# A change to a kernel

A Trainium2 kernel in raw Bass. Each change is traced through the code before it is run; then its result is given, and at the end why.

## The inputs

From the reference program:

~~~python
D_MODEL = 1024
BATCH = 1
SEQ = 256
DEPTH = 1
N_MIXERS = 4
RMS_EPS = 1e-6
N_MOD = 6
SB_HEADS = 16
SB_HEAD_DIM = D_MODEL // SB_HEADS
SB_QBLOCK = 128
GLA_HEADS = 4
GLA_DK = D_MODEL // (2 * GLA_HEADS)
GLA_DV = D_MODEL // GLA_HEADS
GLA_GATE_RANK = 16
GLA_GATE_TAU = 16.0
GLA_CHUNK = 64
GLA_IN = 2 * GLA_HEADS * GLA_DK + 2 * GLA_HEADS * GLA_DV + GLA_GATE_RANK
CONV_WIDTH = 3
DIL_PATTERNS = ((128, 1), (512, 4), (2048, 16))
DIL_GROUPS = len(DIL_PATTERNS)
DIL_HEADS = 8
DIL_HEAD_DIM = 64
DIL_QBLOCK = 128
MOE_GROUPS = 4
MOE_PER_GROUP = 8
MOE_EXPERTS = MOE_GROUPS * MOE_PER_GROUP
MOE_TOPK = 2
MOE_D_FF = D_MODEL // 2
MOE_BLOCK = 128
N_SB = (DEPTH + 3) // N_MIXERS
N_GLA = (DEPTH + 2) // N_MIXERS
N_CONV = (DEPTH + 1) // N_MIXERS
N_DIL = DEPTH // N_MIXERS
DEPTH_2 = 2
HEAD_DIM = 64
Q_BLOCK = 128
NEG_INF = -1e30
A_HEADS = 8
A_LATENT = 256
IDX_HEADS = 8
IDX_DIM = 64
TOPK_MAX = 256
B_HEADS = 4
C_HEADS = 16
REL_BUCKETS = 32
REL_MAX_DIST = 128
PEER_HEADS = 8
def setup_inputs(seed=0):
    out = dict(first_inputs(seed))
    for name, value in second_inputs(seed + 1).items():
        if name != "x":
            out[name + "_2"] = value
    return out
def setup_inputs(seed=0):
    import zlib
    import numpy as np
    out = dict(_drawn_inputs(seed))
    spreads = {}
    factors = {'ada_b': 3.432,
     'norm_g': 3.775,
     'moe_b_grp': 8.0,
     'moe_b_exp': 8.0,
     'norm_mix_2': 5.2,
     'norm_ffn_2': 4.685,
     'norm_final_2': 2.81,
     'a_kv_norm_2': 8.0,
     'b_subln_2': 8.0}
    for name, (base, spread) in spreads.items():
        noise = np.random.default_rng([zlib.crc32(name.encode()), seed]).standard_normal(out[name].shape)
        drawn = base * np.exp(spread * noise) if base else spread * noise
        out[name] = __import__('jax').numpy.asarray(drawn.astype(out[name].dtype))
    for name, factor in factors.items():
        out[name] = (out[name] * factor).astype(out[name].dtype)
    return out
~~~

## The kernel

This version passes the check below. Parts that the changes do not touch are left out, as marked.

~~~python
import math
from contextlib import ExitStack
import concourse.bass as bass
from concourse import mybir
F32 = mybir.dt.float32
BF16 = mybir.dt.bfloat16
U32 = mybir.dt.uint32
I32 = mybir.dt.int32
ALU = mybir.AluOpType
ACT = mybir.ActivationFunctionType
AX_X = mybir.AxisListType.X
P = 128
D = 1024
KC = D // P
T = 256
NT = T // P
HALF = D // 2
# ... lines 18 to 46 left out
RING = 8
BODY = 32
BATCH = 2
UNIT = 32
# ... lines 51 to 73 left out
def rel_bucket_ranges():
# ... lines 75 to 81 left out
    return [(b, bucket.index(b), T - 1 - bucket[::-1].index(b)) for b in sorted(set(bucket))]
def two_block_kernel(nc, I, out):
    with ExitStack() as ctx:
# ... lines 85 to 88 left out
        ps = ctx.enter_context(nc.psum_tensor("psum", [P, 8, HALF], F32))
# ... lines 90 to 101 left out
        before = sb("before", [P, P])
# ... lines 103 to 107 left out
        c_silu = sb("c_silu", [P, 2 * KC])
# ... lines 109 to 121 left out
        def view(at, *shape, dt=F32):
            n = math.prod(shape)
            words = n if dt != BF16 else n // 2
            assert at + words <= AREA, (at, shape)
            v = area[:, at:at + words]
# ... lines 127 to 135 left out
        wring = [view(4096 + 4096 * ((i + 1) % 3), KC, HALF) for i in range(3)]
# ... lines 137 to 140 left out
        AT = 24576
        vec_raw = view(2048, 2, P)
        THIRD = 2 * D
        PIECES = 9 * KC
        BY_STAGE = {"mix1": (0, 4 * KC), "even": (4 * KC, 7 * KC), "odd": (7 * KC, 9 * KC)}
        ada_acc = {"mix1": [view(AT + THIRD * i, THIRD) for i in range(2)]}
        ada_ring = {"mix1": [view(AT + THIRD * (2 + i), THIRD) for i in range(8)]}
# ... lines 148 to 153 stand in the diff
            turns = i // len(ada_ring[stage]) + 1
            for other, (first, last) in BY_STAGE.items():
                if last <= BY_STAGE[stage][0]:
                    turns += len(range(slot, last - first, len(ada_ring[other]))) if slot < len(ada_ring[other]) else 0
            return turns
# ... lines 159 to 161 left out
        x_done = sem("x_done")
        row_loaded = sem("row_loaded")
        ada_loaded = [sem(f"ada_loaded{i}") for i in range(8)]
        ada_direct = sem("ada_direct")
        ada_rows = sem("ada_rows")
        ada_row_out = sem("ada_row_out")
        ada_used = sem("ada_used")
        c_ready = sem("c_ready")
        ada_sums = sem("ada_sums")
        mod_made = sem("mod_made")
# ... lines 172 to 182 left out
        x_parts = sem("x_parts")
# ... lines 184 to 209 left out
        def group(stage, w, kind, src, dst, scale=1.0, by="act", beside=None):
# ... lines 211 to 218 left out
        def sb_groups():
            w = I["sb_w_in"][0]
            for g in range(4):
                group("mix1", w[:, g * HALF:(g + 1) * HALF], "F", hT, qkT[:, 4 * g:4 * g + 4, :], SCALE if g < 2 else 1.0)
            for g in range(2):
                group("mix1", w[:, (4 + g) * HALF:(5 + g) * HALF], "T", hT, v_tok[:, :, g * HALF:(g + 1) * HALF])
            for g in range(2):
                group("mix1", I["sb_w_out"][0][:, g * HALF:(g + 1) * HALF], "T", oT, g, by="residual")
        def even_groups():
# ... lines 228 to 239 left out
            for g in range(2):
                group("even", I["even_w_out_2"][0][:, g * HALF:(g + 1) * HALF], "T", oT, g, by="residual")
        def odd_groups():
            w = I["odd_w_in_2"][0]
            group("odd", w[:, 3072:3088], "C", hT, None, by="dve")
            for g in (0, 2, 1, 3):
                group("odd", w[:, g * HALF:(g + 1) * HALF], "F", hT, qkT[:, 4 * g:4 * g + 4, :], SCALE if g < 2 else 1.0)
            for g in range(2):
                group("odd", w[:, (4 + g) * HALF:(5 + g) * HALF], "T", hT, v_tok[:, :, g * HALF:(g + 1) * HALF])
            for g in range(2):
                group("odd", I["odd_w_out_2"][0][:, g * HALF:(g + 1) * HALF], "T", oT, g, by="residual")
        def peer_groups(layer):
            w = I["peer_w_q_2"][layer]
            for g in range(4):
                group(f"peer{layer}", w[:, g * HALF:(g + 1) * HALF], "F", hT, qkT[:, 4 * g:4 * g + 4, :])
# ... lines 255 to 263 left out
        def x_updates(stage):
            return {"mix1": 0, "moe": 1, "fin1": 2, "even": 3, "peer0": 4, "odd": 5, "peer1": 6, "all": 7}[stage]
# ... lines 266 to 361 left out
        ada_ring["odd"] = [view(30720 + THIRD * i, THIRD) for i in range(3)]
# ... lines 363 to 367 left out
        second_pT = [view(3072 + HALF * i, 2, 2 * P) for i in range(2)]
# ... lines 369 to 371 left out
        WEIGH_SECOND = (4, 3)
        PAIRS_OF = MAPS // 2
# ... lines 374 to 384 left out
        HP = 2 * PEER_HEADS
        GQ = HP // 4
# ... lines 387 to 419 left out
        def keys_at(L, i, t):
            return KEY_PARTS * L + KEY_ORDER[L].index((i, t)) + 2
        def keys_ahead(L, i, t):
            return next((a for a in KEY_ORDER[L][KEY_ORDER[L].index((i, t)) - 1::-1] if a[1] == t), None) if (i, t) != (0, 0) else None
# ... lines 424 to 429 left out
        ADA = [(I["ada_w"][0], 0), (I["ada_w_2"][0], KC), (I["ada_w_2"][1], KC)]
        BIAS_AT = [(0, 64), (1, 0), (1, 48)]
# ... lines 432 to 448 left out
        OUT_OF = {"moe": "mix1", "peer0": "even", "peer1": "odd"}
# ... lines 450 to 462 left out
        ROW_TURN = {"mix1": 1, "moe": 2, "even": 3, "peer0": 4, "odd": 5, "peer1": 6}
        @block.sync
        def _(sp):
            def load_gain_row(vector):
                sp.dma_start(gain_row[:, :], vector.rearrange("(a n) -> a n", a=1).broadcast_to([P, D])).then_inc(named("gain_row_loaded"), 16)
            def load_piece(n):
# ... lines 469 to 478 stand in the diff
                sp.dma_start(ring[i % len(ring)], w[k * P:(k + 1) * P, third % 3 * THIRD:(third % 3 + 1) * THIRD]
                             ).then_inc(ada_loaded[i % len(ring)], 16)
            def load_mixer(stage, first, pieces, begun=0):
                n = first
                for i, (j, g) in enumerate(groups_of(stage)):
                    if i >= begun:
                        load_group(j, g)
                    for _ in range(pieces[i]):
                        load_piece(n)
                        n += 1
            def load_group(n, g):
# ... lines 490 to 494 left out
                slot = wring[n % 3]
                if g["kind"] == "I":
                    sp.dma_start(slot[:, 0:nk, 0:64], w[:, :, 0:64]).then_inc(w_loaded[n % 3], 16)
                    sp.dma_start(slot[:, 0:nk, 64:128], w).then_inc(w_loaded[n % 3], 16)
                elif g["kind"] == "W":
                    sp.dma_start(slot[:, 0:nk, 0:cols], w).then_inc(w_loaded[n % 3], 16)
                    sp.dma_start(slot[:, 0:nk, cols:cols + IDX_HEADS], g["beside"].rearrange("(k p) n -> p k n", p=P),
                                 allow_slow_non_contiguous=True).then_inc(w_loaded[n % 3], 16)
                else:
                    sp.dma_start(slot[:, 0:nk, 0:cols], w).then_inc(w_loaded[n % 3], 16)
# ... lines 505 to 507 left out
            def load_vectors(vectors, loaded):
                for vector, half, at in vectors:
                    rows = vector.shape[0] // P
                    sp.dma_start(vec_raw[at:at + rows, half, :], vector.rearrange("(k p) -> k p", p=P)).then_inc(loaded, 16)
# ... lines 512 to 519 left out
            load_mixer("mix1", KC, [3, 3, 3, 4, 4, 7, 0, 0])
            sp.wait_ge(named("rel_made"), 1)
            for part, cols in ((rel_near, slice(0, T)), (rel_far, slice(T, MAPW))):
                width = cols.stop - cols.start
                sp.dma_start(rel_rows_d[:, :, cols], part[0:REL_HEADS, 0:width].unsqueeze(1).broadcast_to([REL_HEADS, P, width])
# ... lines 525 to 559 left out
            sp.wait_ge(x_done, x_updates("moe"))
# ... lines 561 to 567 left out
            load_gu(EXPERT_BUFS - 1)
            load_down(EXPERT_BUFS - 1)
            load_pass(0)
            load_gain_row(I["final_g"])
# ... lines 572 to 578 stand in the diff
                         allow_slow_non_contiguous=True).then_inc(named("even_vec_loaded"), 16)
            sp.dma_start(subln_raw, I["b_subln_2"][0].rearrange("(p a) -> p a", a=1)).then_inc(named("even_vec_loaded"), 16)
            sp.wait_ge(named("rel_stored"), 32)
            rows = rel_rows_d.tensor
            sp.dma_start(rel_maps[:, :, P:MAPW], bass.AP(rows, P - 1, [[MAPW - 1, P], [P * MAPW, REL_HEADS], [1, T]])
# ... lines 584 to 590 stand in the diff
                    load_group(n, g)
                    if i == 0:
                        sp.wait_ge(named("pair_added"), PAIRS_OF * (L + 1))
                        sp.dma_start(keys_raw[:, :, :], I["peer_sub_keys_2"][L].rearrange("a n d -> n a d")
# ... lines 595 to 597 left out
            piece = BY_STAGE["odd"][0]
            for i, (n, g) in enumerate(groups_of("odd")):
                load_group(n, g)
                if i == 2:
                    sp.wait_ge(x_done, x_updates("odd"))
                    sp.dma_start(forget_col[0:C_HEADS, :], I["odd_b_forget_2"][0].rearrange("(h a) -> h a", a=1)).then_inc(named("forget_loaded"), 16)
                if i == 3:
# ... lines 605 to 607 left out
                    for cols, width in ((slice(P, MAPW), T), (slice(0, P), P)):
                        sp.dma_start(forget_maps[:, :, cols], forget_rows_d[:, 0:width].unsqueeze(0).broadcast_to([P, C_HEADS, width])
# ... lines 610 to 617 left out
            for t in range(NT):
                for half in range(2):
                    cols = slice(half * HALF, (half + 1) * HALF)
# ... lines 621 to 624 left out
        def _(pool):
# ... lines 626 to 649 left out
            for b, first, last in rel_bucket_ranges():
                step(pool.tensor_copy(rel_near[0:REL_HEADS, T - 1 - last:T - first],
                                      rel_heads[0:REL_HEADS, b:b + 1].broadcast_to([REL_HEADS, last - first + 1])))
# ... lines 653 to 658 left out
            for p in range(DSA_HEADS // 2):
                maps = rel_maps[:, 2 * p:2 * p + 2, :]
                pool.tensor_tensor(maps, maps, idx_mask.unsqueeze(1).broadcast_to([P, 2, MAPW]), ALU.add
                                   ).then_inc(named("maps_masked"), 1)
            def peer(stage):
                L = layer_of(stage)
# ... lines 665 to 678 left out
        def _(act):
            step = stepper(act, act_step)
            def roots(stage):
                n = x_updates(stage)
# ... lines 683 to 685 left out
                for i in range(2):
                    if n:
                        act.wait_ge(x_parts, 2 * (n - 1) + i + 1)
# ... lines 689 to 694 left out
            def norm(stage):
                roots(stage)
                n, a, v = NORM[stage]
                act.wait_ge(named("rstd_done"), x_updates(stage) + 1)
# ... lines 699 to 702 left out
            def close_roots(stage):
# ... lines 704 to 707 left out
                if stage in NORM:
                    act.wait_ge(rstd_first, i + 1)
                    act.activation(xn[:, 0, HALF:D], x[:, 0, HALF:D], ACT.Copy, scale=rstd[:, 0:1]).then_inc(xn_high, 1)
# ... lines 711 to 717 left out
            def close_norm(stage):
                close_roots(stage)
                act.wait_ge(named("rstd_done"), x_updates(stage) + 1)
                act.activation(xn[:, 1, HALF:D], x[:, 1, HALF:D], ACT.Copy, scale=rstd[:, 1:2]).then_inc(xn_high, 1)
# ... lines 722 to 736 left out
            def norm_first(stage):
# ... lines 738 to 744 left out
                act.activation(xn[:, 0, HALF:D], x[:, 0, HALF:D], ACT.Copy, scale=rstd[:, 0:1]).then_inc(xn_high, 1)
# ... lines 746 to 757 left out
            def norm_first_between(stage):
# ... lines 759 to 766 left out
                act.activation(xn[:, 0, HALF:D], x[:, 0, HALF:D], ACT.Copy, scale=rstd[:, 0:1]).then_inc(xn_high, 1)
# ... lines 768 to 773 left out
            def norm_second(stage):
# ... lines 775 to 779 left out
                act.activation(xn[:, 1, HALF:D], x[:, 1, HALF:D], ACT.Copy, scale=rstd[:, 1:2]).then_inc(xn_high, 1)
# ... lines 781 to 802 left out
            act.activation(c_silu[:, :], ps[:, 6, 0:2 * KC], ACT.Silu).then_inc(c_ready, 1)
# ... lines 804 to 830 left out
            take_row("mix1", 4)
# ... lines 832 to 850 left out
            for b in range(4):
                act.wait_ge(named("ht_psum"), b + 1)
                act.activation(h_tok[:, b // 2, (b % 2) * HALF:(b % 2 + 1) * HALF], ps[:, b, :],
# ... lines 854 to 865 left out
            roots("fin1")
# ... lines 867 to 925 left out
            for i in range(4):
                idx_relus(2 * i)
                idx_relus(2 * i + 1)
                take(*even[3 + i])
# ... lines 930 to 936 stand in the diff
                split = stage == "peer1"
                groups_here = groups_of(stage)
                if split:
# ... lines 940 to 944 left out
                def copy_tok(b):
                    act.wait_ge(named("ht_psum"), 4 * (L + 1) + b + 1)
                    bank = 4 + b if b < 2 else 2 * (groups_here[1][0] % 2) + b - 2
                    act.activation(h_tok[:, b // 2, (b % 2) * HALF:(b % 2 + 1) * HALF], ps[:, bank, :],
# ... lines 949 to 980 left out
                if split:
# ... lines 982 to 987 left out
                    act.wait_ge(var_done, x_updates(stage) + 1)
# ... lines 989 to 1009 left out
                for b in range(T // BATCH):
                    u, at = b * BATCH // UNIT + 1, b * BATCH % UNIT
                    if u < UNITS and at == EXP_AT:
# ... lines 1013 to 1018 left out
                    if (b + 1) * BATCH == OPEN_AT:
                        act.wait_ge(x_parts, 2 * x_updates(stage) + 1)
                        act.activation(xn[:, 0, :], x[:, 0, :], ACT.Square, accum_out=ssq[:, 0, 0:1]).then_inc(ssq_first, 1)
                    if split and b == 0:
                        act.wait_ge(named("rstd_done"), x_updates(stage) + 1)
                        act.activation(xn[:, 1, HALF:D], x[:, 1, HALF:D], ACT.Copy, scale=rstd[:, 1:2]).then_inc(xn_high, 1)
# ... lines 1025 to 1057 left out
            def odd_exps(p):
                act.wait_ge(named("pair_maxed"), PAIR_BASE["odd"] + p + 1)
                for side in range(2):
                    for t in range(NT):
                        part = both_tiles(forget_maps[:, 2 * p + side, :], t)
                        at = 2 * side + t
# ... lines 1064 to 1097 left out
        def _(pe):
            def project(n, g, pauses={}):
# ... lines 1100 to 1115 left out
                elif g["kind"] in "TW":
                    cols += IDX_HEADS if g["kind"] == "W" else 0
                    for t in range(NT):
                        for k in range(nk):
                            before_row(k)
                            last = pe.matmul(ps[:, b + t, 0:cols], src[:, k, t * P:(t + 1) * P], w[:, k, 0:cols],
                                             start=(k == 0), stop=(k == nk - 1), skip_group_check=bool(pauses))
# ... lines 1123 to 1134 left out
            def odd_scores(p):
                pe.wait_ge(named("pair_added"), PAIR_BASE["odd"] + p)
                pe.wait_ge(proj_out, groups_of("odd")[2 if p < PAIRS_OF // 2 else 4][0] + 1)
                for side in range(2):
                    q, k = map_q(2 * p + side)
                    pe.matmul(ps[:, 4 + side, 0:P], q[:, 0:P], k[:, 0:P], start=True, stop=False, skip_group_check=True)
                for side in range(2):
                    q, k = map_q(2 * p + side)
                    last = pe.matmul(ps[:, 4 + side, P:MAPW], q[:, P:T], k[:, 0:T], start=False, stop=True, skip_group_check=True)
# ... lines 1144 to 1149 left out
            def weigh_first(q):
                pe.wait_ge(named("turned_out"), FIRST_AT + q + 1)
                for h in range(4 * q, 4 * q + 4):
                    lo, p = HEAD * (h % 2), h // 2
                    last = pe.matmul(ps[lo:lo + HEAD, WEIGH_FIRST[p // 4], p % 4 * P:(p % 4 + 1) * P], v_tok[:, 0, h * HEAD:(h + 1) * HEAD],
                                     first_pT[:, h, :], start=True, stop=True, skip_group_check=True)
# ... lines 1156 to 1163 left out
            def weigh_second(p):
                pe.wait_ge(named("turned_out"), SECOND_AT + p + 1)
                bank, at = WEIGH_SECOND[p // 4], p % 4 * P
                for c in range(2):
                    for side in range(2):
                        lo, h = HEAD * side, 2 * p + side
                        last = pe.matmul(ps[lo:lo + HEAD, bank, at:at + P], v_tok[:, c, h * HEAD:(h + 1) * HEAD],
                                         second_pT[p % 2][:, side, c * P:(c + 1) * P], start=(c == 0), stop=(c == 1), skip_group_check=True)
# ... lines 1172 to 1181 left out
            def out_products(n, g, t, ks, first=0, final=KC - 1):
                for k in ks:
                    last = pe.matmul(ps[:, out_bank(n, t), :], oT[:, k, t * P:(t + 1) * P], wring[n % 3][:, k, :],
                                     start=(k == first), stop=(k == final), skip_group_check=True)
# ... lines 1186 to 1220 left out
                pe.wait_ge(hT_low, 2 * (NORM[stage][0] + 1))
                high_rows.append(2 * (NORM[stage][0] + 1))
            def before_row(k):
# ... lines 1224 to 1241 stand in the diff
                                     start=True, stop=True, skip_group_check=True)
                last.then_inc(ada_rows, 1)
            def turn_row(n):
                pe.wait_ge(ada_row_out, n + 1)
                for j in range(4):
                    last = pe.transpose(ps[:, 7, j * P:(j + 1) * P], ada_row[:, j * P:(j + 1) * P], ident[:, :])
                last.then_inc(ada_sums, 1)
            def make_row(stage, bank):
                _, a, v = NORM[stage]
                v += 2
                pe.wait_ge(mod_made, 3 * a + v // 2 + 1)
                for k in range(KC):
                    last = pe.matmul(ps[:, bank + k // 4, k % 4 * P:(k % 4 + 1) * P], mod_cols[:, a, v, k:k + 1].broadcast_to([P, P]),
# ... lines 1255 to 1263 left out
            transpose_norm("mix1")
            pe.wait_ge(c_ready, 1)
            for n in range(KC):
                spread_piece(n)
            turn_row(0)
            hT_made("mix1")
            for i, (n, g) in enumerate(groups_of("mix1")[:-2]):
                project(n, g)
                if i in (2, 4):
                    sum_third(i // 2)
                if i in (3, 5):
                    turn_row(i // 2)
            pe.wait_ge(proj_out, 6)
            def stick_scores(p):
# ... lines 1278 to 1280 left out
                for side in range(2):
                    q, k = map_q(2 * p + side)
                    pe.matmul(ps[:, r + side, 0:T], k[:, 0:P], q, start=True, stop=False, skip_group_check=True)
                for side in range(2):
                    q, k = map_q(2 * p + side)
                    pe.matmul(ps[:, r + side, T:MAPW], k[:, P:T], q[:, P:T], start=False, stop=False, skip_group_check=True)
                for side in range(2):
                    last = pe.matmul(diag_blocks(ps[:, r + side, 0:MAPW]), ident_16[:, :],
                                     ahead_add[:, :].unsqueeze(1).broadcast_to([P, 2, P]),
                                     start=False, stop=False, skip_group_check=True)
                last.then_inc(score_done, 1)
            def stick_sums(p):
# ... lines 1293 to 1295 left out
                for side in range(2):
                    z = ps[:, r + side, :]
                    pe.matmul(z[:, 0:T], neg_tri[:, :], keep[:, side, 0:T], start=False, stop=False, skip_group_check=True)
                    pe.matmul(z[:, T:MAPW], neg_tri[:, :], keep[:, side, T:MAPW], start=False, stop=False, skip_group_check=True)
                for side in range(2):
                    last = pe.matmul(ps[:, r + side, P:T], neg_ones[:, :], keep[:, side, T:MAPW], start=False, stop=True,
                                     skip_group_check=True)
                last.then_inc(named("stick_sum"), 1)
            def stick_values(p):
                pe.wait_ge(named("stick_exp"), p + 1)
                if p == 1:
                    pe.wait_ge(mod_made, 4)
# ... lines 1308 to 1311 left out
                for side in range(2):
                    lo = HEAD * side
                    pe.matmul(o[lo:lo + HEAD, :], v_tok[:, 0, (2 * p + side) * HEAD:(2 * p + side + 1) * HEAD],
                              a[:, side, 0:T], start=True, stop=False, skip_group_check=True)
                for side in range(2):
                    lo = HEAD * side
                    last = pe.matmul(o[lo:lo + HEAD, P:T], v_tok[:, 1, (2 * p + side) * HEAD:(2 * p + side + 1) * HEAD],
                                     a[:, side, T:MAPW], start=False, stop=True, skip_group_check=True)
                last.then_inc(av_done, 1)
            for i in range(PAIRS_OF + 2):
# ... lines 1322 to 1325 left out
                if i == 0:
                    sum_third(3)
                if i == 1:
                    turn_row(3)
                if i >= 2:
                    stick_values(i - 2)
            make_row("mix1", 4)
            pe.wait_ge(av_out, PAIRS_OF)
            project_out("moe")
            out_products(*groups_of("mix1")[-1], 1, range(KC)).then_inc(proj_done, 1)
            def moe_pass(p):
# ... lines 1337 to 1372 left out
                def down(e):
# ... lines 1374 to 1376 left out
                    for f in range(FF // P):
                        for q in range(QUAD):
                            last = pe.matmul(ps[SLOTS * q:SLOTS * (q + 1), 6 + b, 0:DQ], turned_act[b][:, SLOTS * f:SLOTS * (f + 1)],
                                             moe_dn[e % EXPERT_BUFS][:, f, q * DQ:(q + 1) * DQ],
                                             start=(f == 0), stop=(f == FF // P - 1), skip_group_check=True)
                    last.then_inc(named("y_done"), 1)
                def combine(e, first):
# ... lines 1384 to 1386 left out
                    for t in range(NT):
                        for q in range(QUAD):
                            rows = slice(SLOTS * q, SLOTS * (q + 1))
                            last = pe.matmul(ps[:, q, t * DQ:(t + 1) * DQ], turned_comb[b][rows, t, :], y_e[b][rows, :],
                                             start=(first and t == 0), stop=True, skip_group_check=True)
# ... lines 1392 to 1438 left out
            def softmax_attention(stage):
                base, order = PAIR_BASE[stage], PAIR_ORDER[stage]
                def scores(i):
# ... lines 1442 to 1444 left out
                    for side in range(2):
                        q, k = map_q(2 * p + side)
                        pe.matmul(ps[:, 4 + side, 0:P], q[:, 0:P], k[:, 0:P], start=True, stop=False, skip_group_check=True)
                    for side in range(2):
                        q, k = map_q(2 * p + side)
                        last = pe.matmul(ps[:, 4 + side, P:MAPW], q[:, P:T], k[:, 0:T], start=False, stop=True, skip_group_check=True)
# ... lines 1451 to 1460 left out
                def weigh(i):
# ... lines 1462 to 1464 left out
                    if is_diff(stage, p):
# ... lines 1466 to 1468 left out
                        pe.matmul(o, v[:, 0, :], pT[:, 0, 0:T], start=True, stop=False, skip_group_check=True)
                        pe.matmul(o[:, P:T], v[:, 1, :], pT[:, 0, T:MAPW], start=False, stop=True,
                                  skip_group_check=True).then_inc(named("pair_weighed"), 1)
# ... lines 1472 to 1474 left out
                    for side in range(2):
                        lo = HEAD * side
                        pe.matmul(ps[lo:lo + HEAD, 6, 0:T], v_tok[:, 0, (2 * p + side) * HEAD:(2 * p + side + 1) * HEAD],
                                  pT[:, side, 0:T], start=True, stop=False, skip_group_check=True)
                    for side in range(2):
                        lo = HEAD * side
                        last = pe.matmul(ps[lo:lo + HEAD, 6, P:T], v_tok[:, 1, (2 * p + side) * HEAD:(2 * p + side + 1) * HEAD],
                                         pT[:, side, T:MAPW], start=False, stop=True, skip_group_check=True)
                    last.then_inc(named("pair_weighed"), 1)
                for i in range(PAIRS_OF + 3):
                    if i < PAIRS_OF:
                        scores(i)
                    if 2 <= i < PAIRS_OF + 2:
                        turn(i - 2)
# ... lines 1489 to 1495 stand in the diff
                        last.then_inc(named("diff_pe"), 1)
                    if stage == "even" and i == PAIRS_OF:
                        pe.wait_ge(named("diff_act"), 3)
                        for h in range(DIFF_HEADS):
                            last = pe.matmul(ps[:, 2 + h // 2, h % 2 * T:(h % 2 + 1) * T], ident[:, 32 * h:32 * h + 1].broadcast_to([P, P]),
                                             diff_std, start=True, stop=True, skip_group_check=True)
                        last.then_inc(named("diff_pe"), 1)
                    if stage == "even" and i == PAIRS_OF + 1:
                        pe.wait_ge(named("diff_dve"), 1)
                        project_first("even", (4,))
                    if stage == "even" and i == PAIRS_OF + 2:
# ... lines 1507 to 1512 stand in the diff
                        project_first("even", (7, 1, 2))
            transpose_norm("even")
            hT_made("even")
# ... lines 1516 to 1524 left out
            def idx_scores(h):
# ... lines 1526 to 1530 left out
                pe.matmul(z[:, 0:P], q[:, 0:P], k[:, 0:P], start=True, stop=False, skip_group_check=True)
                pe.matmul(z[:, P:MAPW], q[:, P:T], k[:, 0:T], start=False, stop=True, skip_group_check=True).then_inc(score_done, 1)
            pe.wait_ge(proj_out, even[2][0] + 1)
            for i in range(4):
                idx_scores(2 * i)
                idx_scores(2 * i + 1)
                project(*even[3 + i])
                if i in (0, 2):
                    sum_third(4 + i // 2)
                if i in (1, 3):
# ... lines 1541 to 1551 stand in the diff
            pe.wait_ge(named("pair_out"), DSA_HEADS // 2)
            project_first("even", (3,))
            project_second("peer0")
            def peer(stage):
                L = layer_of(stage)
# ... lines 1557 to 1594 left out
                def project_step(i, at):
                    n, g = groups_here[i]
                    b = 2 * (n % 2)
                    if at == 0:
                        pe.wait_ge(w_loaded[n % 3], w_turns(n))
                        pe.wait_ge(proj_out, n - 1)
                    f, k = at // KC, at % KC
                    last = pe.matmul(ps[:, b + f // 2, (f % 2) * T:(f % 2 + 1) * T], wring[n % 3][:, k, f * P:(f + 1) * P],
                                     hT[:, k, :], start=(k == 0), stop=(k == KC - 1), skip_group_check=True)
                    if at == 4 * KC - 1:
                        last.then_inc(proj_done, 1)
                def tile_products(i, t, f, ks):
                    n, _ = groups_here[i]
                    at = f % 2 * T + t * P
                    for k in ks:
                        last = pe.matmul(ps[:, 2 * (n % 2) + f // 2, at:at + P], wring[n % 3][:, k, f * P:(f + 1) * P],
                                         hT[:, k, t * P:(t + 1) * P], start=(k == 0), stop=(k == KC - 1), skip_group_check=True)
# ... lines 1612 to 1747 left out
            pe.wait_ge(mod_made, 9)
# ... lines 1749 to 1761 left out
        def _(dve):
            step = stepper(dve, dve_step)
            def rms(stage):
                n = x_updates(stage)
# ... lines 1766 to 1782 left out
            def norm(stage):
# ... lines 1784 to 1788 left out
                if not n:
                    copy_row(0)
                    dve.wait_ge(named("vec_ready"), 1)
                    take_third(0)
# ... lines 1793 to 1795 left out
            def residual_part(stage, half, t):
                n, g = groups_of(OUT_OF[stage])[half - 2]
                cols = slice(half * HALF, (half + 1) * HALF)
# ... lines 1799 to 1809 left out
            def norm_tile(stage, t, sums_made, var_made, std_made, rstd_made, n):
# ... lines 1811 to 1816 left out
                dve.tensor_scalar(xn[:, t, 0:HALF], x[:, t, 0:HALF], rstd[:, t:t + 1], None, ALU.mult).then_inc(xn_low, 1)
# ... lines 1818 to 1826 left out
            def second_tile(stage, other=False):
# ... lines 1828 to 1831 left out
                dve.sem_inc(x_parts, 2)
                dve.sem_inc(x_done, 1)
                norm_tile(stage, 1, ssq_done, var_done, std_done, named("rstd_done"), x_updates(stage))
            def ada_pieces(first, last):
                for n in range(first, last):
                    stage, i = ada_stage(n)
                    ring = ada_ring[stage]
                    third, k = n // KC, n % KC
                    slot = i % len(ring)
                    dve.wait_ge(ada_loaded[slot], 16 * ada_turns(n))
                    acc = ada_acc[stage][third % 2]
                    c = c_silu[:, ADA[third // 3][1] + k:ADA[third // 3][1] + k + 1]
                    if k == 0:
                        if third >= 3:
                            dve.wait_ge(ada_rows, third - 1)
# ... lines 1847 to 1853 stand in the diff
            def take_third(n):
                dve.wait_ge(ada_sums, n + 1)
                half, at = BIAS_AT[n // 3]
                at += 16 * (n % 3)
                turned = ps[:, 7, :].rearrange("p (j g r) -> p g j r", j=4, g=4)[:, :, :, 0]
                dve.tensor_tensor(mod_cols[:, n // 3, 2 * (n % 3):2 * (n % 3) + 2, :].rearrange("p v (h j) -> p (v h) j", j=4),
                                  turned, vec_cols[:, half, at:at + 16].rearrange("p (g j) -> p g j", j=4), ALU.add).then_inc(mod_made, 1)
                dve.wait_ge(mod_made, n + 1)
            dve.wait_ge(consts_made, 1)
            dve.wait_ge(c_ready, 1)
            norm("mix1")
            ada_pieces(KC, KC + 12)
            copy_row(1)
            ada_pieces(KC + 12, KC + 16)
            take_third(1)
            ada_pieces(KC + 16, KC + 19)
            copy_row(2)
            ada_pieces(KC + 19, 4 * KC)
            take_third(2)
            copy_row(3)
# ... lines 1874 to 1881 left out
            for i in range(PAIRS_OF + 2):
                if i < PAIRS_OF:
                    stick_keep(i)
                if i == 1:
                    take_third(3)
                if i >= 2:
                    take_av(i - 2)
            def moe_pass(p):
                def places(j):
# ... lines 1891 to 1893 left out
                    dve.tensor_tensor(disp.rearrange("p t (e s) -> p t e s", s=SLOTS),
                                      iota[:, 0:SLOTS].unsqueeze(1).unsqueeze(1).broadcast_to(shape),
                                      rank[:, :, QUAD * j:QUAD * (j + 1)].unsqueeze(3).broadcast_to(shape), ALU.is_equal
                                      ).then_inc(named("disp_made"), 1)
                def weighted_places(e):
                    for t in range(NT):
                        last = dve.tensor_scalar(comb[e % 2][:, t, :].rearrange("p (a s) -> p a s", s=SLOTS),
                                                 iota[:, 0:SLOTS].unsqueeze(1).broadcast_to([P, QUAD, SLOTS]),
# ... lines 1902 to 1928 left out
            def moe_route():
# ... lines 1930 to 1945 left out
                step(dve.tensor_tensor(grp_hot[:, :, :], iota[:, 0:GROUPS].unsqueeze(1).broadcast_to([P, NT, GROUPS]),
                                       grp_num.unsqueeze(2).broadcast_to([P, NT, GROUPS]), ALU.is_equal))
                by_group = [P, NT, GROUPS, PER_GROUP]
                step(dve.tensor_tensor(in_all.rearrange("p t (g e) -> p t g e", g=GROUPS),
                                       logits[:, :, GROUPS:GROUPS + EXPERTS].rearrange("p t (g e) -> p t g e", g=GROUPS),
                                       grp_hot.unsqueeze(3).broadcast_to(by_group), ALU.mult))
# ... lines 1952 to 1989 left out
            def residual_tile(stage, t, y):
# ... lines 1991 to 1994 left out
                dve.tensor_tensor(x[:, t, :], x[:, t, :], xn[:, t, :], ALU.add).then_inc(x_parts, 1)
                if t == NT - 1:
                    dve.wait_ge(x_parts, 2 * (r + 1))
                    dve.sem_inc(x_done, 1)
            def open_tile(stage):
# ... lines 2000 to 2007 left out
                if stage in NORM:
                    dve.tensor_scalar(xn[:, 0, 0:HALF], x[:, 0, 0:HALF], rstd[:, 0:1], None, ALU.mult).then_inc(xn_low, 1)
            def last_residual(stage, y_low, y_high):
                L, r = layer_of(stage), x_updates(stage)
                for half, y in enumerate((y_low, y_high)):
                    cols = slice(half * HALF, (half + 1) * HALF)
# ... lines 2014 to 2020 left out
                dve.sem_inc(x_parts, 1)
                dve.sem_inc(x_done, 1)
            def close_var(stage):
                dve.wait_ge(ssq_done, x_updates(stage) + 1)
                step(dve.tensor_tensor(ssq[:, 0, 1:2], ssq[:, 0, 1:2], ssq[:, 1, 1:2], ALU.add))
                dve.tensor_scalar(var[:, 1:2], ssq[:, 0, 1:2], 1.0 / D, EPS, ALU.mult, ALU.add).then_inc(var_done, 1)
            def close_root(stage):
                n = x_updates(stage)
# ... lines 2029 to 2031 left out
            def close_norm(stage):
                close_var(stage)
                close_root(stage)
                dve.tensor_scalar(xn[:, 1, 0:HALF], x[:, 1, 0:HALF], rstd[:, 1:2], None, ALU.mult).then_inc(xn_low, 1)
                for t in range(NT):
                    low_rows(stage, t)
            def final_rows(t, half):
                cols = slice(half * HALF, (half + 1) * HALF)
# ... lines 2040 to 2049 left out
            def norm_rows(stage):
                rms(stage)
                r = x_updates(stage)
                dve.wait_ge(named("gain_row_loaded"), 16 if stage == "fin1" else 32)
                for t in range(NT):
                    dve.scalar_tensor_tensor(x[:, t, :], x[:, t, :], rstd[:, t:t + 1], gain_row[:, :], ALU.mult, ALU.mult).then_inc(x_parts, 1)
                dve.wait_ge(x_parts, 2 * (r + 1))
                dve.sem_inc(x_done, 1)
# ... lines 2058 to 2065 left out
            norm_rows("fin1")
            def softmax_attention(stage, add):
# ... lines 2068 to 2079 left out
                def normed(i):
# ... lines 2081 to 2094 left out
                    else:
                        for t in range(NT):
                            part = side_tiles(sm[b], t)
                            last = dve.tensor_tensor(part, part, sm_inv[b][:, :, t:t + 1].broadcast_to([P, 2, (t + 1) * P]), ALU.mult)
                    last.then_inc(named("pair_normed"), 1)
# ... lines 2100 to 2107 stand in the diff
                        dve.tensor_tensor(diff_o, diff_o, ps[:, 2:4, :].rearrange("p b n -> p (b n)"), ALU.mult).then_inc(named("diff_dve"), 1)
                    if stage == "even" and DIFF_HEADS - 1 <= i < PAIRS_OF - 1:
                        dve.wait_ge(named("maps_masked"), i - DIFF_HEADS + 2)
            norm("even")
            at = BY_STAGE["even"][0]
            dve.wait_ge(named("even_vec_loaded"), 16 * 3)
            lam_pairs = lam_vec.rearrange("p (a b) d -> p a b d", b=2)
# ... lines 2115 to 2121 stand in the diff
            step(dve.reciprocal(kv_std, kv_std))
# ... lines 2123 to 2129 stand in the diff
            dve.wait_ge(named("kv_turned"), 1)
            for c in range(LATENT // P):
                last = dve.tensor_scalar(ckvT[:, c, :], ps[:, 6, c * T:(c + 1) * T], kv_gain[:, c:c + 1], None, ALU.mult)
            last.then_inc(named("latent_dve"), 1)
            dve.wait_ge(proj_out, groups_of("even")[2][0] + 1)
            done = at + 11
            for h in range(IDX_HEADS):
# ... lines 2137 to 2141 left out
                    for t in range(NT):
                        last = dve.scalar_tensor_tensor(both_tiles(idx_score, t), both_tiles(idx_relu[h % 2], t), widx[:, t, h:h + 1],
                                                        both_tiles(idx_score, t), ALU.mult, ALU.add)
                last.then_inc(named("idx_summed"), 1)
# ... lines 2146 to 2154 stand in the diff
            for r in range(DSA_TOP // 8):
                if r == DSA_TOP // 16:
                    take_third(5)
                for t in range(NT):
                    step(dve.max(idx_top, both_tiles(idx_score, t)))
# ... lines 2160 to 2167 stand in the diff
                L = layer_of(stage)
                split = stage == "peer1"
                first_tile(stage, not split)
                def mark(ins):
# ... lines 2172 to 2175 left out
                def find_picks(u, first_head, count):
# ... lines 2177 to 2179 left out
                    at = t * HP + GQ * i + 2 * first_head
                    nq, nk = 2 * count, count * PEER_K
                    rows = [(at + j, key_score[:, at + j, :], key_left[:, j, :]) for j in range(nq)]
# ... lines 2183 to 2204 left out
                    first = slice(at, at + nq, 2)
                    second = slice(at + 1, at + nq, 2)
                    mine = slice(at, at + nq)
                    dve.tensor_copy(key_num[:, mine, :], key_at[:, mine, :])
                    mark(dve.tensor_tensor(cand[:, 0:count, :].rearrange("p h (a b) -> p h a b", b=PEER_K),
                                           key_top[:, first, :].unsqueeze(3).broadcast_to(square),
                                           key_top[:, second, :].unsqueeze(2).broadcast_to(square), ALU.add))
# ... lines 2212 to 2248 left out
                    for hits, place, _, _ in sides:
                        last = dve.tensor_tensor(hits, iota_16[:, :].unsqueeze(1).broadcast_to([P, nk, PEER_K]),
                                                 place.unsqueeze(2).broadcast_to([P, nk, PEER_K]), ALU.is_equal)
# ... lines 2252 to 2254 left out
                    for hits, _, own, _ in sides:
                        as_heads = hits.rearrange("p (h k) m -> p h k m", h=count)
                        last = dve.tensor_tensor(as_heads, as_heads, key_num[:, own, :].unsqueeze(2).broadcast_to(square), ALU.mult)
# ... lines 2258 to 2270 left out
                def gates(u):
                    mine = slice(u * GH, (u + 1) * GH)
                    full = [P, GH, PEER_K]
                    dve.tensor_tensor(gate[:, mine, :], best[:, mine, :], best[:, mine, 0:1].broadcast_to(full), ALU.subtract
# ... lines 2275 to 2290 left out
                def weights(first, count):
                    used = L * T + first + count - RING
                    dve.wait_ge(named("gelu_done"), batches_at(L, first + count - 1))
                    if used > 0:
                        dve.wait_ge(named("v_used"), used)
# ... lines 2296 to 2310 left out
                if split:
                    residual_part(stage, 1, 1)
                    dve.wait_ge(named("x_quarters"), 4 * (TILED[stage] + 1))
                    dve.sem_inc(x_parts, 2)
                    dve.sem_inc(x_done, 1)
                others = iter(())
                dve.wait_ge(named("h_tok_ready"), 4 * (L + 1) + 2)
                for m in range(T):
# ... lines 2319 to 2324 left out
                    if split and m == 0:
                        dve.wait_ge(ssq_done, x_updates(stage) + 1)
                        step(dve.tensor_tensor(ssq[:, 0, 1:2], ssq[:, 0, 1:2], ssq[:, 1, 1:2], ALU.add))
                        dve.tensor_scalar(var[:, 1:2], ssq[:, 0, 1:2], 1.0 / D, EPS, ALU.mult, ALU.add).then_inc(var_done, 1)
                    if split and m == 1:
                        dve.wait_ge(std_done, x_updates(stage) + 1)
                        dve.reciprocal(rstd[:, 1:2], std[:, 1:2]).then_inc(named("rstd_done"), 1)
                        dve.wait_ge(named("rstd_done"), x_updates(stage) + 1)
                        dve.tensor_scalar(xn[:, 1, 0:HALF], x[:, 1, 0:HALF], rstd[:, 1:2], None, ALU.mult).then_inc(xn_low, 1)
# ... lines 2334 to 2360 left out
            at = BY_STAGE["odd"][0]
# ... lines 2362 to 2440 left out
~~~

## The check

Each version is built for the chip and then run in the instruction-level simulator with its race detector on. The run must end, and the outputs must be finite and agree with the reference within bounds. A version can fail by a data race, a semaphore race, a deadlock, NaN or inf, wrong values, a read of memory that it has not written, or a refusal by the build. The simulator fills memory that was never written with NaN and refuses most reads of bytes that still belong to an earlier tile. The race detector takes semaphore waits and drains, with what follows from them, as order. Queue order serves between TensorE's matmuls and transposes, except in the row-tile case below; on another engine it does not order a compute instruction's write after an earlier compute instruction's read, whatever the distance. It also counts as data races, when nothing orders them, two engines on one PSUM bank and 32-partition quadrant, reads included; two matmuls from different row tiles of one tiling mode into one bank and quadrant; and two Pool instructions in which different Q7 cores both read or both write the same 16 partitions, the cores being counted from each operand's start partition. A wait on an engine's compute instruction covers its earlier compute instructions. Most reads of SBUF or PSUM bytes last written under another tensor's name are refused, padding included.

## Change 1, to the kernel above

~~~diff
--- before.py
+++ after.py
@@ -148,6 +148,11 @@
         ada_row = view(3584, HALF)
         def ada_stage(n):
             return next((stage, n - first) for stage, (first, last) in BY_STAGE.items() if first <= n < last)
+        SPREAD = (0, 6)
+        def spread_by(n):
+            return KC * SPREAD.index(n // KC) + n % KC + 1
+        def summed_by(n):
+            return n + 1 - KC * sum(third < n // KC for third in SPREAD)
         def ada_turns(n):
             stage, i = ada_stage(n)
             slot = i % len(ada_ring[stage])
@@ -469,10 +474,10 @@
                 stage, i = ada_stage(n)
                 ring = ada_ring[stage]
                 used = n - len(ring)
-                if i >= len(ring) and used < KC:
-                    sp.wait_ge(ada_direct, used + 1)
+                if i >= len(ring) and used // KC in SPREAD:
+                    sp.wait_ge(ada_direct, spread_by(used))
                 elif i >= len(ring):
-                    sp.wait_ge(ada_used, used - KC + 1)
+                    sp.wait_ge(ada_used, summed_by(used))
                 third = n // KC
                 k = n % KC
                 w = ADA[third // 3][0]
@@ -572,7 +577,7 @@
             overflow(sp, load_overflow)
             for n, g in groups_of("even")[:2]:
                 load_group(n, g)
-            sp.wait_ge(x_done, x_updates("even"))
+            sp.wait_ge(x_parts, 2 * x_updates("fin1") - 1)
             sp.dma_start(lam_vec.rearrange("p a d -> p (a d)"), I["b_lambda_2"].rearrange("e a d -> e (a d)").broadcast_to([P, 4 * HEAD])
                          ).then_inc(named("even_vec_loaded"), 16)
             sp.dma_start(kv_gain, I["a_kv_norm_2"][0].rearrange("(k p) -> p k", p=P),
@@ -584,7 +589,7 @@
                          ).then_inc(named("rel_loaded"), 16)
             sp.dma_start(rel_maps[:, :, 0:P], bass.AP(rows, 2 * P - 1, [[MAPW - 1, P], [P * MAPW, REL_HEADS], [1, P]])
                          ).then_inc(named("rel_loaded"), 16)
-            load_mixer("even", BY_STAGE["even"][0], [0, 0, 3, 5, 6, 4, 4, 2, 0, 0, 0], begun=2)
+            load_mixer("even", BY_STAGE["even"][0], [0, 0, 5, 4, 5, 2, 0, 0, 4, 4, 0], begun=2)
             def peer(stage):
                 L = layer_of(stage)
                 for i, (n, g) in enumerate(groups_of(stage)):
@@ -930,7 +935,7 @@
             for n, g in even[7:9]:
                 take(n, g)
             take_row("even", 2)
-            act.wait_ge(ada_sums, 7)
+            act.wait_ge(ada_sums, 6)
             softmax_attention("even")
             def peer(stage):
                 L = layer_of(stage)
@@ -1224,18 +1229,25 @@
                 if k == KC // 2 and high_rows:
                     pe.wait_ge(hT_high, high_rows.pop())
             def spread_piece(n):
-                pe.wait_ge(ada_loaded[n % len(ada_ring["mix1"])], 16 * ada_turns(n))
+                stage, i = ada_stage(n)
+                third, k = n // KC, n % KC
+                ring = ada_ring[stage]
+                slot = i % len(ring)
+                at = ADA[third // 3][1] + k
+                pe.wait_ge(ada_loaded[slot], 16 * ada_turns(n))
+                if k == 0 and third:
+                    pe.wait_ge(mod_made, third)
                 for g in range(4):
-                    last = pe.matmul(ps[32 * g:32 * (g + 1), 7, :], c_silu[:, n:n + 1].broadcast_to([P, 32]),
-                                     ada_ring["mix1"][n % len(ada_ring["mix1"])][:, g * HALF:(g + 1) * HALF],
-                                     start=(n == 0), stop=(n == KC - 1), skip_group_check=True)
+                    last = pe.matmul(ps[32 * g:32 * (g + 1), 7, :], c_silu[:, at:at + 1].broadcast_to([P, 32]),
+                                     ring[slot][:, g * HALF:(g + 1) * HALF],
+                                     start=(k == 0), stop=(k == KC - 1), skip_group_check=True)
                 last.then_inc(ada_direct, 1)
-                if n == KC - 1:
-                    pe.wait_ge(ada_direct, KC)
+                if k == KC - 1:
+                    pe.wait_ge(ada_direct, spread_by(n))
                     pe.sem_inc(ada_rows, 1)
             def sum_third(n):
                 stage, _ = ada_stage(n * KC)
-                pe.wait_ge(ada_used, KC * n)
+                pe.wait_ge(ada_used, summed_by(KC * n + KC - 1))
                 pe.wait_ge(mod_made, n)
                 for g in range(4):
                     last = pe.matmul(ps[32 * g:32 * (g + 1), 7, :], ones[:, 0:32], ada_acc[stage][n % 2][:, g * HALF:(g + 1) * HALF],
@@ -1489,7 +1501,9 @@
                     if stage == "even" and i == 3:
                         pe.wait_ge(row_loaded, 16 * ROW_TURN["even"])
                     if stage == "even" and i == PAIRS_OF - 1:
+                        turn_row(6)
                         pe.wait_ge(named("diff_act"), 1)
+                        pe.wait_ge(mod_made, 7)
                         for h in range(DIFF_HEADS):
                             last = pe.matmul(ps[32 * h:32 * (h + 1), 7, 0:T], ones[:, 0:32], diff_sq[:, h, :], start=True, stop=True,
                                              skip_group_check=True)
@@ -1507,6 +1521,9 @@
                         project_first("even", (0,))
                     if i >= 3:
                         weigh(i - 3)
+                    if stage == "even" and 2 <= i < 2 + KC // 2:
+                        spread_piece(6 * KC + 2 * (i - 2))
+                        spread_piece(6 * KC + 2 * (i - 2) + 1)
                     if stage == "even" and i == PAIRS_OF + 1:
                         project_first("even", (5, 6))
                     if stage == "even" and i == PAIRS_OF + 2:
@@ -1541,11 +1558,9 @@
                     turn_row(4 + i // 2)
             pe.wait_ge(named("latent_dve"), CKV_TURNED)
             project(*even[7])
-            sum_third(6)
             project(*even[8])
             pe.wait_ge(proj_out, even[8][0])
             make_row("even", 2)
-            turn_row(6)
             pe.wait_ge(proj_out, even[8][0] + 1)
             pe.wait_ge(named("idx_relu_done"), IDX_HEADS)
             softmax_attention("even")
@@ -1847,7 +1862,7 @@
                         dve.tensor_scalar(acc, ring[slot], c, None, ALU.mult).then_inc(ada_used, 1)
                     else:
                         dve.scalar_tensor_tensor(acc, ring[slot], c, acc, ALU.mult, ALU.add).then_inc(ada_used, 1)
-                    dve.wait_ge(ada_used, n - KC + 1)
+                    dve.wait_ge(ada_used, summed_by(n))
             def copy_row(n):
                 dve.wait_ge(ada_rows, n + 1)
                 dve.tensor_copy(ada_row, ps[:, 7, :]).then_inc(ada_row_out, 1)
@@ -2100,8 +2115,12 @@
                 for i in range(PAIRS_OF + 1):
                     if i < PAIRS_OF:
                         scored(i)
+                    if stage == "even" and i == PAIRS_OF - 1:
+                        take_third(6)
                     if i >= 1:
                         normed(i - 1)
+                    if stage == "even" and i == PAIRS_OF - 2:
+                        copy_row(6)
                     if stage == "even" and i == PAIRS_OF:
                         dve.wait_ge(named("diff_pe"), 2)
                         diff_o = oT[:, 4:8, :].rearrange("p h t -> p (h t)")
@@ -2115,7 +2134,7 @@
             step(dve.tensor_tensor(lam_prod[:, :, :], lam_pairs[:, :, 0, :], lam_pairs[:, :, 1, :], ALU.mult))
             dve.tensor_reduce(lam_sum, lam_prod[:, :, :], AX_X, ALU.add).then_inc(named("latent_dve"), 1)
             dve.tensor_scalar(subln_col, subln_raw, 1.0 - LAM_INIT, None, ALU.mult).then_inc(named("latent_dve"), 1)
-            ada_pieces(at, at + 3)
+            ada_pieces(at, at + 5)
             dve.wait_ge(named("latent_act"), 2)
             dve.tensor_scalar(kv_std, kv_ssq, 1.0 / LATENT, EPS, ALU.mult, ALU.add).then_inc(named("latent_dve"), 1)
             dve.wait_ge(named("latent_act"), 3)
@@ -2123,7 +2142,7 @@
             for t in range(NT):
                 last = dve.tensor_scalar(ckv_tok[:, t, :], ckv_tok[:, t, :], kv_std[:, t:t + 1], None, ALU.mult)
             last.then_inc(named("latent_dve"), 1)
-            ada_pieces(at + 3, at + 11)
+            ada_pieces(at + 5, at + 11)
             dve.wait_ge(named("latent_act"), 4)
             step(dve.tensor_tensor(neg_lam, lam_exp[:, 1:2], lam_exp[:, 0:1], ALU.subtract))
             step(dve.tensor_scalar(neg_lam, neg_lam, -LAM_INIT, None, ALU.add))
@@ -2146,9 +2165,9 @@
                 dve.wait_ge(named("idx_summed"), h + 1)
                 if h in (1, 7):
                     copy_row(4 + h // 7)
-                if h == 5:
+                if h == 3:
                     take_third(4)
-                now = {1: 4, 3: 4, 5: 5}.get(h, 0)
+                now = {1: 4, 3: 1}.get(h, 0)
                 ada_pieces(done, done + now)
                 done += now
             dve.wait_ge(named("idx_causal"), 1)
@@ -2160,8 +2179,6 @@
                     step(dve.match_replace(both_tiles(idx_score, t), idx_top, both_tiles(idx_score, t), TAKEN))
             dve.tensor_scalar(idx_mask, idx_score, TAKEN, NEG, ALU.not_equal, ALU.mult).then_inc(named("idx_masked"), 1)
             dve.wait_ge(named("rel_loaded"), 32)
-            copy_row(6)
-            take_third(6)
             softmax_attention("even", lambda p: rel_maps[:, DSA_HEADS // 2 + p, :].unsqueeze(1).broadcast_to([P, 2, MAPW])
                               if is_diff("even", p) else rel_maps[:, 2 * p:2 * p + 2, :])
             def peer(stage):
~~~

### Trace

1. Hunks in order.
- Helpers `SPREAD`, `spread_by` and `summed_by` are new.
- `load_piece` waits on `ada_direct` or `ada_used` through them.
- SP's gate before `lam_vec`, `kv_gain`, `subln_raw`, `rel_maps` and the even pieces moves from `x_done` to `x_parts`.
- The even piece schedule becomes `[0,0,5,4,5,2,0,0,4,4,0]`.
- ACT's `ada_sums` wait before even attention drops from 7 to 6.
- `spread_piece` is generalised (bank 7, `c_silu`, ring), and `sum_third` has a new count.
- PE attention gains `turn_row(6)`, a `mod_made` 7 wait and eight `spread_piece` calls. `sum_third(6)` and the old `turn_row(6)` go.
- DVE: new `ada_used` wait, `copy_row(6)` and `take_third(6)` inside attention, splits 5 and 6, and h=3 in place of h=5.

2. Counts. Thirds are n//8. For n=0..7, `spread_by` is 1..8; for n=48..55 it is 9..16. `summed_by(8)` = 1, `summed_by(47)` = 48-8 = 40, `summed_by(56)` = 57-16 = 41. DVE now sums thirds 1 to 5 (40 pieces), skips third 6 and resumes at 56, so its 41st increment is piece 56. For mix1 nothing changes. `sum_third(4)` asks for `summed_by(39)` = 32, the old `KC*4`. `sum_third(7)` asks for 48, and pieces 56..63 are increments 41..48. The counts agree.

3. Do DVE's calls cover exactly 32..47? at=32: `ada_pieces(32,37)`, then `(37,43)`, then `done`=43. h=1 takes 43..46 and h=3 takes 47. Third 6 is no longer taken by DVE. SP issues 5+4+5+2 = 16 pieces by group 5 and 4+4 after groups 8 and 9, 24 in all. Complete.

4. Can SP and DVE block each other? Piece 42 follows the load of group 4, as in the old schedule (3+5 pieces ended at 39, and 40..45 followed group 4). Piece 46 follows group 5, whose ring slot needs group 2 projected. DVE has already waited `proj_out` for `groups_of("even")[2]`. Piece 47 is in the same batch. No cycle here.

5. Idx loop. PE i=0 does `sum_third(4)`; DVE h=1 does `copy_row(4)`, making `ada_row_out` 5. PE i=1 runs `turn_row(4)` after idx scores 2 and 3 and `project(*even[4])`. DVE at h=3 now waits `ada_sums` 5. Does that turn depend on DVE past h=3? It needs scores 2 and 3, group 4's weights, and `ada_row_out` 5 from h=1. The score for h=3 is already consumed. PE i=2 then does `sum_third(5)`, which needs `ada_used` 40 (piece 47, h=3) and `mod_made` 5 (h=3). `copy_row(5)` stays at h=7 and `take_third(5)` stays in the top-k loop. It progresses.

6. Spread in attention. PE i=2 issues 48 and 49, i=3 issues 50 and 51, i=4 issues 52 and 53, i=5 issues 54 and 55. The column is `ADA[2][1]+k` = 8+k, the one DVE used. `ada_loaded[slot]` is waited to `16*ada_turns(n)`, and loads are still in n order, so turns match. At k=0 `mod_made` 6 is waited: DVE's last bank 7 read, `take_third(5)`, is complete. Flags are start at 48 and stop at 55. The four matmuls write different quadrants, each clearing only its own quadrant bits.

7. Is SP stuck on pieces 48..55? With ring length L up to 8, piece 48 waits `summed_by(48-L)`, at most 40, already met. Later ones may wait `spread_by(used)`, which PE meets by spreading an earlier piece. Load of group 9 needs group 6 and group 10 needs group 7, both projected before attention. The output groups are needed only from i=9. The even ring's length is left out, but no length up to 8 gives a cycle.

8. Row handshake, with `PAIRS_OF` = 8. After piece 55 PE waits `ada_direct` 16 and raises `ada_rows` to 7. Thirds 0..5 gave 6, so it is the seventh. DVE at i=6, after `normed(5)`, runs `copy_row(6)`, waiting 7. PE at i=7 runs `scores(7)`, `turn(5)`, then `turn_row(6)`, which needs `ada_row_out` 7. DVE at i=7 runs `scored(7)`, fed by `scores(7)` already issued, then waits `ada_sums` 7. PE then waits `diff_act` 1 and `mod_made` 7. `take_third(6)` precedes `normed(7)` and does not need the diff sums. `weigh(4)` comes later on PE; DVE's `scored(7)` would stall only if it needed that output, and its waits are left out. `diff_act` 1 was already awaited at this point. No printed cycle.

9. `ada_row` hazards. `copy_row(6)` overwrites it after DVE saw `ada_sums` 6, so `turn_row(5)` has finished reading. Bank 7: `turn_row(6)` writes after `ada_row_out` 7, and the diff sums write after `mod_made` 7, so DVE's read is closed. Printed attention products use banks 4, 5 and 6, and the norm broadcast 2 and 3. The diff pair's `o` bank and the turn bank are left out; nothing printed puts them in 7.

10. ACT's wait of 6 instead of 7. The old value covered `sum_third(6)` reading `ada_acc` and `turn_row(6)` reading `ada_row`. The accumulators are now last read by `sum_third(5)`, before `ada_sums` 6. `ada_row` (words 3584..4095) and the ring stay live into i=7 and i=5. `second_pT` covers 3584..4095 but belongs to `weigh_second`, in the odd layer. The even attention buffers and the ring's address are left out, so an overlap cannot be shown.

11. SP gate. `2*x_updates("fin1")-1` = 3. mix1's residual brings `x_parts` to 2; 3 is the MoE residual of tile 0, +1 by DVE. That add follows the whole combine, since both tiles share the last expert's combine, so expert weights and their PE readers are behind it. Tile 1's residual and the fin1 norm touch `x`, `xn`, `rstd` and `gain_row`, none a printed target of these loads. DVE alone raises `x_parts`, in order, so the third increment is unique. Full placement of `rel_maps` and the ring is left out.

12. `ada_pieces` for third 7 waits `ada_rows` 6 and third 8 waits 7; both are reached. Odd pieces 56.. with i≥3 wait `summed_by(used)`, and their thirds 7 and 8 are not in `SPREAD`. Consumers of third 6 (`mod_made` 7) belong to the last layer, after even attention.

13. Forecast. Counts, handshakes and bank 7 close on printed lines. The riskiest new access is the diff sums' write into bank 7 behind `take_third(6)`, closed by `pe.wait_ge(mod_made, 7)`. What remains is overlap of unseen views with the longer-lived ring and `ada_row`, and with the earlier gate; nothing printed shows one. A pass is expected.

Verdict before the run: it passes the check (chance of passing: 72 in 100).

### Result

The version passed the check. It also gave the right result on a Trainium2 chip.

## Why change 1 passed

A near version deadlocked:

~~~text
DeadlockException: Deadlock detected!
simulate(): machine quiescent with 23 timeline(s) still parked — deadlock:
  core 0 I-10297: parked on SemWait { wait: SyncWait { sync_type: semaphore, id: 247, ant_name: Some("pair_normed"), wait_mode: sem_ge_imm, wait_value: Some(1), wait_reg: None }, receive_overhead_ns: 29 }
  core 0 I-14761: parked on SemWait { wait: SyncWait { sync_type: semaphore, id: 214, ant_name: Some("pair_exp"), wait_mode: sem_ge_imm, wait_value: Some(4), wait_reg: None }, receive_overhead_ns: 7 }
[cut]
~~~

From that version to this one:

~~~diff
--- before.py
+++ after.py
@@ -936,5 +936,5 @@
                 take(n, g)
             take_row("even", 2)
-            act.wait_ge(ada_sums, 7)
+            act.wait_ge(ada_sums, 6)
             softmax_attention("even")
             def peer(stage):
~~~

The riskiest place is ACT's gate before the even attention. The printed `last.then_inc(ada_sums, 1)` is in `turn_row`, and the seventh comes from `turn_row(6)`. The change moves that call into PE's attention loop at `i == PAIRS_OF - 1`, which is i=7. It waits `ada_row_out` 7, which DVE gives in `copy_row(6)` at `i == PAIRS_OF - 2`, after `normed(5)`. Those normalisations need ACT's exponentials, which ACT issues only inside `softmax_attention("even")`.

With `act.wait_ge(ada_sums, 7)` ahead of that call, ACT waits for an event its own attention work must enable: a cycle. The near version differs only in this value, and its message shows waits parked on `pair_normed` at 1 and on `pair_exp` at 4. These are likely PE's turn and DVE's normalisation, starved because ACT never enters; the message does not name the engines.

`act.wait_ge(ada_sums, 6)` breaks the cycle. The sixth increment is `turn_row(5)`, which PE issues before its attention. It still places ACT's attention after `sum_third(5)` and `turn_row(5)`. Bank 7 is kept in order by `mod_made` 6 before the first spread and `pe.wait_ge(mod_made, 7)` before the diff sums. The rule, that a wait must not precede work its increment depends on, comes from the code; the message confirms it.

The trace in hindsight. Step 8 decided most of it: it traced `copy_row(6)`, `turn_row(6)` and `take_third(6)` in the right order, 7 for 7. Step 10 took up ACT's wait only as memory protection. It did not say that keeping 7 would deadlock, so the real reason for the new value was missed, though step 8 holds the facts for it. Steps 7, 8, 9, 10 and 11 rested partly on left-out lines: the even ring's length, `scored`'s waits, the diff pair's bank, and the placement of ring, attention buffers and `rel_maps`. The pass settles that the checker found no race, overlap or deadlock there, and the chip run gave the right result.

To carry over. When a producer moves from before a phase into it, check every engine's wait ahead of that phase: a wait for the moved increment deadlocks if the increment needs that engine's work inside the phase.
